# A change to a kernel

A Trainium2 kernel in Tile. Each change is traced through the code before it is run; then its result is given, and at the end why.

## The inputs

From the reference program:

~~~python
D_MODEL = 1024
BATCH = 1
SEQ = 2048
DEPTH = 1
EPS = 1e-6
HG_HEADS = 8
HG_DK = 128
HG_DV = 128
HG_KW = HG_HEADS * HG_DK
HG_WIDTH = HG_HEADS * HG_DV
HG_CHUNK = 64
M2_HEADDIM = 64
M2_WIDTH = D_MODEL
M2_HEADS = M2_WIDTH // M2_HEADDIM
M2_GROUPS = 2
M2_STATE = 128
M2_CONV = 4
M2_CHUNK = 128
M2_CONV_DIM = M2_WIDTH + 2 * M2_GROUPS * M2_STATE
MIX_WIDTH = HG_WIDTH + M2_WIDTH
IN_COLS = 2 * HG_KW + 2 * HG_WIDTH + M2_WIDTH + M2_CONV_DIM + M2_HEADS
kernel_name = "hymba_style_hgrn2_mamba2_hybrid"
_first_inputs = setup_inputs
_narrow_inputs = setup_inputs
~~~

The reference program's inputs, by name, type and shape:

~~~text
x: float32 [1, 2048, 1024]
norm_w: float32 [1, 1024]
w_in: float32 [1, 1024, 6672]
hg_lb_logits: float32 [2, 1024]
hg_norm_w: float32 [1, 1024]
m2_conv_w: float32 [1, 4, 1536]
m2_conv_b: float32 [1, 1536]
m2_dt_bias: float32 [1, 16]
m2_a_log: float32 [1, 16]
m2_d_skip: float32 [1, 16]
m2_norm_w: float32 [1, 1024]
w_out: float32 [1, 2048, 1024]
final_norm_w: float32 [1024]
~~~

## The kernel

This version passes the check below. Parts that the changes do not touch are left out, as marked.

~~~python
from contextlib import ExitStack
import concourse.bass as bass
import concourse.tile as tile
from concourse import mybir
from concourse._compat import with_exitstack
F32 = mybir.dt.float32
F32R = mybir.dt.float32r
I32 = mybir.dt.int32
AF = mybir.ActivationFunctionType
ALU = mybir.AluOpType
AX = mybir.AxisListType
PSUM = bass.MemoryType.PSUM
DRAM = bass.MemoryType.DRAM
P = 128
D = 1024
KT = D // P
S = 2048
TB = 512
NTB = S // TB
WIN = 128
NW = TB // WIN
# ... lines 22 to 24 left out
NCT = 52
PRE = 3
@with_exitstack
def hybrid_layer(ctx, tc, xT, wt, wdt, wout, small, rows, out):
    nc = tc.nc
    V, A, G, T = nc.vector, nc.scalar, nc.gpsimd, nc.tensor
    cp = ctx.enter_context(tc.tile_pool(name="cp", bufs=1))
    wp = ctx.enter_context(tc.tile_pool(name="wp", bufs=2))
    dp = ctx.enter_context(tc.tile_pool(name="dp", bufs=1, space=DRAM))
    pj = ctx.enter_context(tc.tile_pool(name="pj", bufs=2, space=PSUM))
    px = ctx.enter_context(tc.tile_pool(name="px", bufs=6, space=PSUM))
    def bank(name):
        return px.tile([P, TB], F32, tag="mx", name=name)
    ident = cp.tile([P, P], F32, name="ident")
    ones = cp.tile([P, P], F32, name="ones")
    triu = cp.tile([P, P], F32, name="triu")
    G.memset(ones, 1.0)
    G.affine_select(out=ident, in_=ones, pattern=[[-1, P]], compare_op=ALU.is_equal,
                    fill=0.0, base=0, channel_multiplier=1)
# ... lines 44 to 50 stand in the diff
    m2n = sm[:, 32:40]
    cw = sm[:, 40:88].rearrange("p (c j) -> p c j", j=4)
# ... lines 53 to 65 stand in the diff
    wtiles = {}
    state = {"next": 0, "att": 0}
    def w_emit(i):
        c = worder[i]
        raw = wp.tile([P, KT, P], F32, tag="raw", bufs=3, name=f"wr{i}")
        state["wdma"] = nc.sync.dma_start(raw, wt[c])
        hi = wp.tile([P, KT, P], F32R, tag="wh", bufs=5, name=f"wh{i}")
        lo = wp.tile([P, KT, P], F32R, tag="wl", bufs=5, name=f"wl{i}")
        A.copy(hi, raw)
        V.tensor_sub(lo, raw, hi.bitcast(F32))
        wtiles[i] = (hi, lo)
    def w_get(i):
        while state["next"] < min(len(worder), i + PRE):
            w_emit(state["next"])
            state["next"] += 1
# ... lines 81 to 94 stand in the diff
    lb = cp.tile([P, HG], F32, name="lb")
    oml = cp.tile([P, HG], F32, name="oml")
    lmx = cp.tile([P, HG], F32, name="lmx")
    le = cp.tile([P, HG, 2], F32, name="le")
    V.tensor_tensor(lmx, lbl[:, :, 0], lbl[:, :, 1], op=ALU.max)
    for r in range(2):
        V.tensor_tensor(le[:, :, r], lbl[:, :, r], lmx, op=ALU.subtract)
    A.activation(le, le, AF.Exp)
    V.tensor_tensor(lmx, le[:, :, 0], le[:, :, 1], op=ALU.add)
    V.reciprocal(lmx, lmx)
    V.tensor_tensor(lb, le[:, :, 0], lmx, op=ALU.mult)
    V.tensor_scalar(oml, lb, -1.0, 1.0, ALU.mult, ALU.add)
    negA = cp.tile([P, M2H], F32, name="negA")
    A.activation(negA, rw[:, 16:32], AF.Exp)
    V.tensor_scalar(negA, negA, -1.0, None, ALU.mult)
    md32 = cp.tile([P, 32], F32, name="md32")
# ... lines 111 to 115 left out
    for b in (2, 8):
        nb = 32 // b
        bm = cp.tile([P, nb], F32, name=f"bm{b}")
        V.tensor_reduce(bm, md32.rearrange("p (k r) -> p k r", r=b), axis=AX.X, op=ALU.add)
        bm4 = bm.rearrange("p (g j) -> p g j", j=4)
        m = cp.tile([P, nb // 4, 6, b], F32, name=f"mask{b}")
        for slot, blk in enumerate((0, 1, 2, 1, 0, 0)):
            V.tensor_copy(m[:, :, slot, :], bm4[:, :, blk].unsqueeze(2).broadcast_to([P, nb // 4, b]))
        masks[b] = m.bitcast(I32)
    atts = []
    for i in range(2):
        att = cp.tile([P, NW, P], F32, name=f"att{i}")
        V.memset(att, 0.0)
        atts.append(att)
    hgS = cp.tile([P, HG, P], F32, name="hgS")
    m2S = cp.tile([P, 8, P], F32, name="m2S")
    V.memset(hgS, 0.0)
    V.memset(m2S, 0.0)
    hist = cp.tile([P, 12, 3], F32, name="hist")
    V.memset(hist, 0.0)
    rstg = cp.tile([P, NTB, 2, NW], F32, name="rstg")
    V.memset(rstg, 1.0)
# ... lines 138 to 144 stand in the diff
    V.tensor_add(sel, md32[0:32, 0:16], md32[0:32, 16:32])
    mix_d = [[dp.tile([P, TB], F32, name=f"mixd{e}_{t}") for t in range(NTB)] for e in range(16)]
    rg_d = [dp.tile([32, P], F32, name=f"rgd{t}") for t in range(2)]
    cs_d = [dp.tile([NW * M2H, P], F32, name=f"csd{t}") for t in range(NTB)]
    mid = ExitStack()
    hp = mid.enter_context(tc.tile_pool(name="hp", bufs=2))
    mp = mid.enter_context(tc.tile_pool(name="mp", bufs=2))
    KB2 = 512
    SLOTS = {"t1": (KB2, 2), "t2": (KB2, 2), "t3": (768, 2), "t4": (KB2, 2), "t5": (KB2, 1), "t6": (KB2, 1),
             "t7": (KB2, 1), "t8": (KB2, 1), "t9": (KB2, 3), "ta": (KB2, 2), "mb2": (896, 1), "mb8": (896, 1)}
    def slot(tag, shape, name):
        n, bufs = SLOTS[tag]
        t = mp.tile([P, n], F32, tag=tag, bufs=bufs, name=name)
        m = 1
        for z in shape:
            m *= z
        t = t[:, 0:m]
        if len(shape) == 1:
            return t
# ... lines 164 to 210 stand in the diff
        return ps
    def transpose4(dst_ps, src):
        for w in range(NW):
            T.transpose(dst_ps[:, w * P:(w + 1) * P], src[:, w * P:(w + 1) * P], ident)
    n64 = NW * M2H
    def dt_unit(tb, r):
        def p0():
            hh, hl = hts[tb]
            ps = pj.tile([P, TB], F32, tag="pj", name=f"dt{tb}")
            for n in range(2 * KT):
                T.matmul(ps[0:32, :], lhsT=wd[:, n % KT, :], rhs=(hh, hl)[n // KT][:, n % KT, :],
                         start=(n == 0), stop=(n == 2 * KT - 1))
            r["dT"] = slot("t3", [TB], f"dT{tb}")
            A.copy(r["dT"][0:32, :], ps[0:32, :])
        def st(nm, bufs=1):
            return mp.tile([P, NW, M2H], F32, tag=nm, bufs=bufs, name=f"{nm}{tb}")
        def m0():
            dT = r["dT"]
            pn = bank(f"dtn{tb}")
            for w in range(NW):
                T.matmul(pn[:, w * 16:(w + 1) * 16], lhsT=dT[0:32, w * P:(w + 1) * P], rhs=sel,
                         start=True, stop=True)
            bc = lambda a: a.unsqueeze(1).broadcast_to([P, NW, M2H])
            xd, u, s_, s2, pl = st("xd"), st("du"), st("ds"), st("ds2"), st("dpl")
            dt = st("dt", 2)
            V.tensor_tensor(xd, pn[:, :n64].rearrange("p (w h) -> p w h", h=M2H), bc(dtb), op=ALU.add)
# ... lines 237 to 239 left out
            V.tensor_scalar(s_, u, 2.0, None, ALU.add)
# ... lines 241 to 243 left out
            V.tensor_scalar(pl, s2, 2.0 / 17, 2.0 / 15, ALU.mult, ALU.add)
            for c in (13, 11, 9, 7, 5, 3, 1):
                V.tensor_tensor(pl, pl, s2, op=ALU.mult)
                V.tensor_scalar(pl, pl, 2.0 / c, None, ALU.add)
            V.tensor_tensor(pl, pl, s_, op=ALU.mult)
            V.scalar_tensor_tensor(dt, xd, 0.0, pl, op0=ALU.max, op1=ALU.add)
            a = st("xd")
            V.tensor_tensor(a, dt, bc(negA), op=ALU.mult)
            r["dt"], r["a"] = dt, a
        def m1():
            dt = r["dt"]
            pc = bank(f"cs{tb}")
            af = r["a"].rearrange("p w h -> p (w h)")
            T.matmul(pc[:, 0:n64], lhsT=triu, rhs=af, start=True, stop=True)
            T.matmul(pc[:, n64:2 * n64], lhsT=ones, rhs=af, start=True, stop=True)
            cs, ecl, dec = st("cs", 2), st("ecl", 2), st("dec", 2)
            pcv = pc[:, 0:2 * n64].rearrange("p (z w h) -> p z w h", z=2, h=M2H)
            V.tensor_copy(cs, pcv[:, 0])
            V.tensor_tensor(dec, pcv[:, 1], cs, op=ALU.subtract)
            A.activation(ecl, pcv[:, 1], AF.Exp)
            A.activation(dec, dec, AF.Exp)
            V.tensor_tensor(dec, dec, dt, op=ALU.mult)
            pt = bank(f"cst{tb}")
            T.transpose(pt[0:n64, 0:P], cs.rearrange("p w h -> p (w h)"), ident)
            cst = mp.tile([n64, P], F32, tag="cst", bufs=1, name=f"cst{tb}")
# ... lines 269 to 275 stand in the diff
        G.tensor_copy(u[:, 0:3], hist[:, c, :])
        G.tensor_copy(hist[:, c, :], u[:, TB:TB + 3])
        A.activation(dst, u[:, 3:], AF.Identity, bias=cb_[:, c:c + 1], scale=cw[:, c, 3:4])
        for j in (2, 1, 0):
            V.scalar_tensor_tensor(dst, u[:, j:j + TB], cw[:, c, j:j + 1], dst, op0=ALU.mult, op1=ALU.add)
        A.activation(u[:, 3:], dst, AF.Sigmoid)
        G.tensor_tensor(dst, dst, u[:, 3:], op=ALU.mult)
    def bc_unit(tb, g, ws, r):
        nm = f"{g}_{tb}"
        def p0():
            r["BT"] = slot("t5", [TB], f"BT{nm}")
            conv_silu(proj(hts[tb], w_get(ws[0]), f"pB{nm}"), 8 + g, f"B{nm}", r["BT"])
        def p1():
            r["CT"] = slot("t4", [TB], f"CT{nm}")
            conv_silu(proj(hts[tb], w_get(ws[1]), f"pC{nm}"), 10 + g, f"C{nm}", r["CT"])
        def m0():
            BT, CT = r["BT"], r["CT"]
            pB = bank(f"tB{nm}")
            transpose4(pB, BT)
            Bn = mp.tile([P, NW, P], F32, tag="Bn", bufs=2, name=f"Bn{nm}")
            A.copy(Bn.rearrange("p w n -> p (w n)"), pB)
            pc = bank(f"cb{nm}")
            for w in range(NW):
                sl = slice(w * P, (w + 1) * P)
                T.matmul(pc[:, sl], lhsT=BT[:, sl], rhs=CT[:, sl], start=True, stop=True)
            cbT = mp.tile([P, NW, P], F32, tag="cb", bufs=2, name=f"cbT{nm}")
# ... lines 302 to 308 stand in the diff
        csb = mp.tile([P, NW, 2, P], F32, tag="csb", bufs=2, name=f"csb{nm}")
        src = cs_d[tb].rearrange("(w h) t -> w h t", h=M2H)[:, h0:h0 + 2, :]
        nc.sync.dma_start(csb, src.partition_broadcast(P))
        ecs = mp.tile([P, NW, P], F32, tag="ecsT", bufs=2, name=f"ecs{nm}")
        for i in range(2):
            ps_ = slice(64 * i, 64 * i + 64)
            A.activation(ecs[ps_], csb[ps_, :, i, :], AF.Exp)
        for w in range(NW):
            for i in range(2):
                V.tensor_scalar(csb[:, w, i, :], csb[:, w, i, :], dts["cs"][:, w, h0 + i:h0 + i + 1],
                                0.0, ALU.subtract, ALU.min)
        csf = csb.rearrange("p w h t -> p (w h t)")
# ... lines 321 to 332 stand in the diff
        def p1():
            pz = proj(hts[tb], w_get(ws[1]), f"pz{nm}")
# ... lines 335 to 340 stand in the diff
            xn = slot("t6", [TB], f"xn{nm}")
            A.copy(xn, pxn)
            r["xdt"], xdc = slot("mb2", [TB], f"xdt{nm}"), slot("mb8", [TB], f"xdc{nm}")
            V.tensor_tensor(v4(xdc), v4(xn), sc(dts["dec"]), op=ALU.mult)
            V.tensor_tensor(v4(r["xdt"]), v4(xn), sc(dts["dt"]), op=ALU.mult)
# ... lines 346 to 352 stand in the diff
                T.matmul(pS[:, sl], lhsT=bc["Bn"][:, w, :], rhs=xdc[:, sl], start=True, stop=True)
            St = slot("t9", [NW, P], f"mS{nm}")
            prevs = [carry["S"]]
            for w in range(NW):
                dst = m2S[:, ct, :] if (w == NW - 1 and last) else St[:, w, :]
                for i in range(2):
                    sl = slice(i * 64, i * 64 + 64)
                    V.scalar_tensor_tensor(dst[:, sl], prevs[w][:, sl], dts["ecl"][:, w, h0 + i:h0 + i + 1],
                                           pS[:, w * P + i * 64:w * P + i * 64 + 64],
                                           op0=ALU.mult, op1=ALU.add)
                prevs.append(dst)
            carry["S"] = prevs[NW]
            r["prevs"] = prevs
            pd = bank(f"yd{nm}")
            for w in range(NW):
                for i in range(2):
                    T.matmul(pd[64 * i:64 * i + 64, w * P:(w + 1) * P],
                             lhsT=xdt[:, w * P + i * 64:w * P + i * 64 + 64], rhs=csb[:, w, i, :],
                             start=True, stop=True)
            r["y"] = y = slot("t8", [TB], f"y{nm}")
# ... lines 373 to 379 stand in the diff
                T.matmul(po[:, sl], lhsT=prevs[w], rhs=bc["CT"][:, sl], start=True, stop=True)
            t = ecs.rearrange("p w t -> p (w t)")
            V.tensor_tensor(t, po, t, op=ALU.mult)
            V.tensor_tensor(y, y, t, op=ALU.add)
            V.tensor_tensor(y, y, r["sz"], op=ALU.mult)
            nc.sync.dma_start(mix_d[8 + ct][tb], y)
            if c == 0:
                sq["acc"] = slot("ta", [TB], f"sqa{nm}")
                A.activation(sq["acc"], y, AF.Square)
# ... lines 389 to 400 stand in the diff
        by32 = lambda a: a.rearrange("p (w t) -> p w t", t=32)
        def pf():
            f, k = slot("t1", [TB], f"f{nm}"), slot("t2", [TB], f"k{nm}")
            ps = proj(hts[tb], w_get(ws[0]), f"pf{nm}")
            A.activation(f, ps, AF.Sigmoid)
            A.activation(k, ps, AF.Sigmoid, scale=-1.0)
            V.tensor_scalar(f, f, oml[:, hd:hd + 1], lb[:, hd:hd + 1], ALU.mult, ALU.add)
            V.tensor_scalar(k, k, oml[:, hd:hd + 1], None, ALU.mult)
            r["f"], r["k"] = f, k
        def pq():
            r["mvA"] = mvA = slot("t3", [NQ, 48], f"mvA{nm}")
            ps = proj(hts[tb], w_get(ws[1]), f"pq{nm}")
            mq = mvA[:, :, 0:32]
            A.activation(mq, by32(ps), AF.Sigmoid)
            V.tensor_tensor(mq, by32(ps), mq, op=ALU.mult)
        def pv():
            ps = proj(hts[tb], w_get(ws[2]), f"pv{nm}")
            r["vT"] = slot("t5", [TB], f"vT{nm}")
            A.copy(r["vT"], ps)
        def pg():
            ps = proj(hts[tb], w_get(ws[3]), f"pg{nm}")
            r["sg"] = sg = slot("t4", [TB], f"sg{nm}")
            A.activation(sg, ps, AF.Sigmoid)
            V.tensor_tensor(sg, ps, sg, op=ALU.mult)
        def quarters(ps, cols):
            k = r["k"]
            for w in range(NW):
                for j in range(4):
                    Q = 4 * w + j
                    T.matmul(ps[32 * j:32 * j + 32, 48 * w:48 * w + 48], lhsT=k[:, 32 * Q:32 * Q + 32],
                             rhs=cols(Q), start=True, stop=True)
        def m0():
# ... lines 433 to 439 left out
            psA = bank(f"A{nm}")
            quarters(psA, lambda Q: mvA[:, Q, :])
            r["MB2"] = MB2 = slot("mb2", [64, 7, 2], f"MB2_{nm}")
# ... lines 443 to 446 left out
            r["tot"] = tot = mp.tile([P, 256], F32, tag="tot2", bufs=1, name=f"tot2_{nm}")
# ... lines 448 to 450 left out
            r["atq"] = atq = mp.tile([P, NW, 32], F32, tag="atq", bufs=1, name=f"atq{nm}")
            V.tensor_tensor(k2[:, :, 0], k2[:, :, 0], f2[:, :, 1], op=ALU.mult)
            pA = psA[:, 0:192].rearrange("p (w c) -> p w c", w=NW)
            V.tensor_tensor(atq, pA[:, :, 0:32], md32.unsqueeze(1).broadcast_to([P, NW, 32]), op=ALU.mult)
            V.copy_predicated(atq.rearrange("p w (g r) -> p w g r", r=2)[:, :, :, 1],
                              maskPi.unsqueeze(1).broadcast_to([P, NW, 16]), pA[:, :, 32:48])
        def level(b):
# ... lines 458 to 462 left out
            tb_ = lambda j, n: tt[:, :, j].unsqueeze(2).broadcast_to([P, ng, n])
            V.tensor_tensor(mb[:, :, 4, :], mb[:, :, 3, :], tb_(2, b), op=ALU.mult)
            V.tensor_tensor(mb[:, :, 5:7, :], mb[:, :, 2:5:2, :],
                            tt[:, :, 1].unsqueeze(2).unsqueeze(3).broadcast_to([P, ng, 2, b]), op=ALU.mult)
            ps = bank(f"B{b}_{nm}")
            quarters(ps, lambda Q: mb[:, Q * gq:(Q + 1) * gq, 1:7, :].rearrange("p g s r -> p g (s r)"))
            if b == 2:
                r["MB8"] = MB8 = slot("mb8", [16, 7, 8], f"MB8_{nm}")
                nx = MB8[:, :, 0:4, :].rearrange("p g s (j r) -> p g s j r", r=2)
                src = mb.rearrange("p (g s) j r -> p g s j r", s=4)
                t0 = tot.rearrange("p (g s j) -> p g s j", s=4, j=4)[:, :, :, 0]
                A.copy(nx[:, :, :, 0, :], src[:, :, :, 0, :])
# ... lines 475 to 502 left out
        def m1():
            level(2)
        def m2():
# ... lines 506 to 508 left out
            for j in range(4):
                qs = slice(32 * j, 32 * j + 32)
                G.tensor_copy(att[qs, :, qs], r["atq"][qs])
            pvn = bank(f"vn{nm}")
            transpose4(pvn, r["vT"])
            r["v"] = slot("t6", [TB], f"v{nm}")
            A.copy(r["v"], pvn)
        def m3():
            tot, k, qa, att, v = r["tot"], r["k"], r["qa"], r["att"], r["v"]
            ph = bank(f"H{nm}")
            phw = ph[:, 0:384].rearrange("p (w c) -> p w c", w=NW)
            for w in range(NW):
                for i in range(2):
                    o = w * P + 64 * i
                    T.matmul(phw[64 * i:64 * i + 32, w, 0:32], lhsT=k[:, o:o + 32], rhs=qa[:, o + 32:o + 64],
                             start=True, stop=True)
            t32 = tot.rearrange("p (g j) -> p g j", j=2)
            q32 = qa.rearrange("p (g j r) -> p g j r", j=2, r=32)
            k32 = k.rearrange("p (g j r) -> p g j r", j=2, r=32)
            b32 = lambda j: t32[:, :, j].unsqueeze(2).broadcast_to([P, 8, 32])
            V.tensor_tensor(q32[:, :, 1, :], q32[:, :, 1, :], b32(0), op=ALU.mult)
            V.tensor_tensor(k32[:, :, 0, :], k32[:, :, 0, :], b32(1), op=ALU.mult)
            t64 = mp.tile([P, 8], F32, tag="tot64", bufs=1, name=f"tot64_{nm}")
            V.tensor_tensor(t64, t32[:, :, 0], t32[:, :, 1], op=ALU.mult)
            for w in range(NW):
                o = w * P
                T.matmul(phw[0:64, w, 32:96], lhsT=k[:, o:o + 64], rhs=qa[:, o + 64:o + 128], start=True, stop=True)
            t64v = t64.rearrange("p (g j) -> p g j", j=2)
            q64 = qa.rearrange("p (g j r) -> p g j r", j=2, r=64)
            k64 = k.rearrange("p (g j r) -> p g j r", j=2, r=64)
            b64 = lambda j: t64v[:, :, j].unsqueeze(2).broadcast_to([P, NW, 64])
            V.tensor_tensor(k64[:, :, 0, :], k64[:, :, 0, :], b64(1), op=ALU.mult)
            V.tensor_tensor(q64[:, :, 1, :], q64[:, :, 1, :], b64(0), op=ALU.mult)
            r["tw"] = tw = mp.tile([P, NW], F32, tag="totw", bufs=1, name=f"totw_{nm}")
            V.tensor_tensor(tw, t64v[:, :, 0], t64v[:, :, 1], op=ALU.mult)
            A.copy(att[0:32, :, 32:64], phw[0:32, :, 0:32])
            A.copy(att[64:96, :, 96:128], phw[64:96, :, 0:32])
            A.copy(att[0:64, :, 64:128], phw[0:64, :, 32:96])
            pk = bank(f"kT{nm}")
            transpose4(pk, k)
            r["kn"] = slot("t8", [TB], f"kn{nm}")
            A.copy(r["kn"], pk)
        def m4():
            kn, v, tw, qa, att = r["kn"], r["v"], r["tw"], r["qa"], r["att"]
            pS = bank(f"hS{nm}")
            for w in range(NW):
                sl = slice(w * P, (w + 1) * P)
                T.matmul(pS[:, sl], lhsT=kn[:, sl], rhs=v[:, sl], start=True, stop=True)
            St = slot("t9", [NW, P], f"hSt{nm}")
            prevs = [carry["S"]]
            for w in range(NW):
                dst = hgS[:, hd, :] if (w == NW - 1 and last) else St[:, w, :]
                V.scalar_tensor_tensor(dst, prevs[w], tw[:, w:w + 1], pS[:, w * P:(w + 1) * P],
                                       op0=ALU.mult, op1=ALU.add)
                prevs.append(dst)
            carry["S"] = prevs[NW]
            po = bank(f"o{nm}")
            for w in range(NW):
                sl = slice(w * P, (w + 1) * P)
                T.matmul(po[:, sl], lhsT=att[:, w, :], rhs=v[:, sl], start=True, stop=False)
                T.matmul(po[:, sl], lhsT=qa[:, sl], rhs=prevs[w], start=False, stop=True)
            on = slot("ta", [TB], f"on{nm}")
            ss = mp.tile([P, NW], F32, tag="hss", bufs=2, name=f"hss{nm}")
            A.activation(on, po, AF.Square)
            V.tensor_reduce(ss, on.rearrange("p (w e) -> p w e", w=NW), axis=AX.X, op=ALU.add)
            rr = mp.tile([P, NW], F32, tag="hr", bufs=2, name=f"hr{nm}")
            rstd_cols(rr, ss, P)
            r["on"] = on2 = on
            V.tensor_tensor(on2.rearrange("p (w e) -> p w e", w=NW), po.rearrange("p (w e) -> p w e", w=NW),
                            rr.unsqueeze(2).broadcast_to([P, NW, P]), op=ALU.mult)
        def m5():
            sg = r["sg"]
            poT = bank(f"oT{nm}")
# ... lines 582 to 604 stand in the diff
            wslot[key] = len(worder)
            worder.append(c)
        return wslot[key]
    def hg_phase(half):
        out_ = []
        for hd in range(HG):
            carry = {"S": hgS[:, hd, :]}
            ws = [need(half, c) for c in (8 + hd, hd, 16 + hd, 24 + hd)]
            for i in range(2):
                out_.append((hg_unit, (2 * half + i, hd, ws, carry, i == 1, {})))
            if half == 0 and hd in (3, 5):
                out_.append((stats, (2 if hd == 3 else 3,)))
# ... lines 617 to 647 stand in the diff
        def m0():
            pt = bank(f"rgt{half}")
            T.transpose(pt[0:32, 0:P], rstg.rearrange("p a g w -> p (a g w)"), ident)
# ... lines 651 to 733 stand in the diff
    import concourse.bacc as _bacc
    from concourse.bass_utils import run_bass_kernel_spmd as _run
    c = np.ascontiguousarray
    x, w_in, w_out = np.asarray(x), np.asarray(w_in), np.asarray(w_out)
    xT = c(x[0].reshape(NTB, TB, KT, P).transpose(0, 3, 2, 1))
    w = w_in[0]
    wt = c(w[:, :NCT * P].reshape(KT, P, NCT, P).transpose(2, 1, 0, 3))
    wdt = c(w[:, NCT * P:].reshape(KT, P, 16).transpose(1, 0, 2))
    wo = c(w_out[0].reshape(16, P, KT, P))
    pk = lambda a: np.asarray(a).reshape(-1, P).T
    small = c(np.concatenate([
        pk(norm_w[0]),
# ... lines 746 to 751 left out
    rows = c(np.concatenate([np.asarray(m2_dt_bias[0]), np.asarray(m2_a_log[0]), np.asarray(m2_d_skip[0])]))
    arrays = {"xT": xT, "wt": wt, "wdt": wdt, "wout": wo, "small": small, "rows": rows}
    nc = _bacc.Bacc("TRN2", target_bir_lowering=False, num_devices=1)
    args = [nc.dram_tensor(n, a.shape, mybir.dt.from_np(a.dtype), kind="ExternalInput").ap()
            for n, a in arrays.items()]
    args.append(nc.dram_tensor("outT", (NTB, P, KT, TB), F32, kind="ExternalOutput").ap())
    with tile.TileContext(nc) as tc:
        hybrid_layer(tc, *args)
    r = _run(nc, [arrays], core_ids=[0])
    o = r.results[0]["outT"]
    return c(o.transpose(0, 3, 2, 1).reshape(1, S, D))
~~~

## The check

Each version is built for the chip and then run in the instruction-level simulator with its race detector on. The run must end, and the outputs must be finite and agree with the reference within bounds. A version can fail by a data race, a semaphore race, a deadlock, NaN or inf, wrong values, a read of memory that it has not written, or a refusal by the build. The simulator fills memory that was never written with NaN and refuses most reads of bytes that still belong to an earlier tile. Tile gives a tile its slot at its first write; tiles of one tag take their slots in the order in which the code first writes them, while other ready work may be reordered; a deadlock over slots is found when the kernel is built.

## Change 1, to the kernel above

~~~diff
--- before.py
+++ after.py
@@ -44,7 +44,7 @@
     G.affine_select(out=triu, in_=ones, pattern=[[1, P]], compare_op=ALU.is_ge,
                     fill=0.0, base=0, channel_multiplier=-1)
     sm = cp.tile([P, 108], F32, name="sm")
-    nc.sync.dma_start(sm, small)
+    nc.scalar.dma_start(sm, small)
     nw = sm[:, 0:8]
     lbl = sm[:, 8:24].rearrange("p (h r) -> p h r", r=2)
     hgn = sm[:, 24:32]
@@ -53,13 +53,13 @@
     cb_ = sm[:, 88:100]
     fnw = sm[:, 100:108]
     rw = cp.tile([P, 48], F32, name="rw")
-    nc.sync.dma_start(rw, rows.partition_broadcast(P))
+    nc.gpsimd.dma_start(rw, rows.partition_broadcast(P))
     dtb = rw[:, 0:16]
     dsk = cp.tile([P, 8], F32, name="dsk")
     rsk = rows[32:48].rearrange("(c h) -> h c", h=2)
     for i in range(2):
-        nc.sync.dma_start(dsk[64 * i:64 * i + 64, :], rsk[i].partition_broadcast(64))
-    mhalf = cp.tile([P, 8], F32, name="mhalf")
+        nc.gpsimd.dma_start(dsk[64 * i:64 * i + 64, :], rsk[i].partition_broadcast(64))
+    mhalf = cp.tile([P, 1], F32, name="mhalf")
     G.memset(mhalf, -0.5)
     worder = []
     wpos = {}
@@ -81,14 +81,14 @@
         return wtiles[i]
     def rstd_cols(r, ss, n):
         G.tensor_scalar(r, ss, 1.0 / n, EPS, ALU.mult, ALU.add)
-        G.tensor_tensor(r, r, mhalf[:, :NW], op=ALU.pow)
-    def ss_cols(acc, ps):
+        G.tensor_tensor(r, r, mhalf.broadcast_to([P, NW]), op=ALU.pow)
+    def ss_cols(acc, ps, k=0, n=1):
         for w in range(NW):
             T.matmul(ps[:, 2 * w:2 * w + 2], lhsT=acc[:, w * P:(w + 1) * P], rhs=ones[:, 0:2],
-                     start=True, stop=True)
+                     start=(k == 0 and w == 0), stop=(k == n - 1 and w == NW - 1))
         return ps[:, 0:2 * NW].rearrange("p (w r) -> p w r", r=2)[:, :, 0]
     def bcast_cols(r, pool, ps, name):
-        dg = pool.tile([P, NW, P], F32, tag="pacc", bufs=2, name=f"dg_{name}")
+        dg = pool.tile([P, NW, P], F32, tag="dg", bufs=1, name=f"dg_{name}")
         for w in range(NW):
             V.tensor_scalar(dg[:, w, :], ident, r[:, w:w + 1], None, ALU.mult)
         T.matmul(ps, lhsT=ones, rhs=dg.rearrange("p w t -> p (w t)"), start=True, stop=True)
@@ -138,7 +138,7 @@
     rsx = cp.tile([P, NTB, NW], F32, name="rsx")
     wd = cp.tile([P, KT, 32], F32R, name="wd")
     wdr = cp.tile([P, KT, 16], F32, name="wdr")
-    nc.sync.dma_start(wdr, wdt)
+    nc.gpsimd.dma_start(wdr, wdt)
     A.copy(wd[:, :, 0:16], wdr)
     V.tensor_sub(wd[:, :, 16:32], wdr, wd[:, :, 0:16].bitcast(F32))
     sel = cp.tile([32, 16], F32, name="sel")
@@ -164,47 +164,83 @@
         names = "abcd"[:len(shape)]
         return t.rearrange(f"p ({' '.join(names)}) -> p {' '.join(names)}",
                            **{c: v for c, v in zip(names[1:], shape[1:])})
-    def stats(tb):
-        acc = hp.tile([P, TB], F32, tag="pacc", bufs=2, name=f"pacc{tb}")
-        for c in range(4):
-            xr = wp.tile([P, 2, TB], F32, tag="raw", bufs=3, name=f"xa{tb}_{c}")
-            nc.sync.dma_start(xr, xT[tb, :, 2 * c:2 * c + 2, :])
-            A.activation(xr, xr, AF.Square)
-            if c == 0:
-                V.tensor_add(acc, xr[:, 0, :], xr[:, 1, :])
+    hts = {}
+    def first_load(tb, tags):
+        xs = []
+        for tag in tags:
+            k = len(xs)
+            if tag in SLOTS:
+                t = slot(tag, [TB], f"x{tb}_{k}").unsqueeze(1)
+            elif tag == "csb":
+                t = mp.tile([P, 2, TB], F32, tag=tag, bufs=2, name=f"x{tb}_{k}")
             else:
-                for k in range(2):
-                    V.tensor_add(acc, acc, xr[:, k, :])
-        ssv = ss_cols(acc, bank(f"ss{tb}"))
-        ssb = hp.tile([P, NW], F32, tag="ssb", bufs=2, name=f"ssb{tb}")
-        V.tensor_copy(ssb, ssv)
-        rstd_cols(rsx[:, tb, :], ssb, D)
+                t = mp.tile([P, 1, TB], F32, tag=tag, bufs=2, name=f"x{tb}_{k}")
+            n = t.shape[1]
+            nc.sync.dma_start(t, xT[tb, :, k:k + n, :])
+            xs += [t[:, i, :] for i in range(n)]
+        return xs
+    def x_rstd(tb, ssv):
+        r = rsx[:, tb, :]
+        V.tensor_copy(r, ssv)
+        rstd_cols(r, r, D)
+    def stats_pe(tb, xs):
+        ps = bank(f"ss{tb}")
+        for k in range(KT):
+            sq = mp.tile([P, TB], F32, tag="cb", bufs=2, name=f"sq{tb}_{k}")
+            A.activation(sq, xs[k], AF.Square)
+            ssv = ss_cols(sq, ps, k, KT)
+        x_rstd(tb, ssv)
+    def stats(tb, xs=None):
+        acc = hp.tile([P, TB], F32, tag="pacc", bufs=1, name=f"pacc{tb}")
+        if xs is not None:
+            for k in range(KT):
+                if k == 0:
+                    A.activation(acc, xs[k], AF.Square)
+                    continue
+                sq = mp.tile([P, TB], F32, tag="cb", bufs=2, name=f"sq{tb}_{k}")
+                A.activation(sq, xs[k], AF.Square)
+                G.tensor_tensor(acc, acc, sq, op=ALU.add)
+        else:
+            for c in range(4):
+                xr = wp.tile([P, 2, TB], F32, tag="raw", bufs=3, name=f"xa{tb}_{c}")
+                nc.sync.dma_start(xr, xT[tb, :, 2 * c:2 * c + 2, :])
+                A.activation(xr, xr, AF.Square)
+                if c == 0:
+                    V.tensor_add(acc, xr[:, 0, :], xr[:, 1, :])
+                else:
+                    for k in range(2):
+                        V.tensor_add(acc, acc, xr[:, k, :])
+        x_rstd(tb, ss_cols(acc, bank(f"ss{tb}")))
     def after_w():
         return tc.issue_after(state["wdma"].ins) if "wdma" in state else ExitStack()
-    def prep(tb):
+    def prep(tb, xs=None):
         ps = bank(f"hb{tb}")
         bcast_cols(rsx[:, tb, :], hp, ps, f"h{tb}")
-        rs = hp.tile([P, TB], F32, tag="pacc", bufs=2, name=f"prs{tb}")
+        rs = hp.tile([P, TB], F32, tag="pacc", bufs=1, name=f"prs{tb}")
         A.copy(rs, ps)
         hh = hp.tile([P, KT, TB], F32R, tag="hh", name=f"hh{tb}")
         hl = hp.tile([P, KT, TB], F32R, tag="hl", name=f"hl{tb}")
+        E = V if tb == 0 else G
         for c in range(4):
-            xr = wp.tile([P, 2, TB], F32, tag="raw", bufs=3, name=f"xb{tb}_{c}")
-            with after_w():
-                nc.sync.dma_start(xr, xT[tb, :, 2 * c:2 * c + 2, :])
+            if xs is None:
+                xr = wp.tile([P, 2, TB], F32, tag="raw", bufs=3, name=f"xb{tb}_{c}")
+                with after_w():
+                    nc.sync.dma_start(xr, xT[tb, :, 2 * c:2 * c + 2, :])
+                xk = [xr[:, 0, :], xr[:, 1, :]]
+            else:
+                xk = xs[2 * c:2 * c + 2]
             for k in range(2):
                 kk = 2 * c + k
-                V.scalar_tensor_tensor(xr[:, k, :], xr[:, k, :], nw[:, kk:kk + 1], rs,
-                                       op0=ALU.mult, op1=ALU.mult)
-            A.copy(hh[:, 2 * c:2 * c + 2, :], xr)
-            V.tensor_sub(hl[:, 2 * c:2 * c + 2, :], xr, hh[:, 2 * c:2 * c + 2, :].bitcast(F32))
+                V.scalar_tensor_tensor(xk[k], xk[k], nw[:, kk:kk + 1], rs, op0=ALU.mult, op1=ALU.mult)
+                A.copy(hh[:, kk, :], xk[k])
+                E.tensor_tensor(hl[:, kk, :], xk[k], hh[:, kk, :].bitcast(F32), op=ALU.subtract)
         hts[tb] = (hh, hl)
     def proj(h, w, name):
         hh, hl = h
         wh, wl = w
         ps = pj.tile([P, TB], F32, tag="pj", name=name)
         n = 0
-        for a, b in ((wh, hh), (wh, hl), (wl, hh)):
+        for a, b in ((wh, hh), (wl, hh), (wh, hl)):
             for k in range(KT):
                 T.matmul(ps, lhsT=a[:, k, :], rhs=b[:, k, :], start=(n == 0), stop=(n == 23))
                 n += 1
@@ -269,7 +305,7 @@
             A.copy(cst, pt[0:n64, 0:P])
             nc.sync.dma_start(cs_d[tb], cst)
             r.update(cs=cs, ecl=ecl, dec=dec)
-        return [p0], [m0, m1]
+        return [p0], [(2, m0), (4, m1)]
     def conv_silu(ps, c, name, dst):
         u = slot("t3", [TB + 3], f"u_{name}")
         A.copy(u[:, 3:], ps)
@@ -302,7 +338,7 @@
             V.tensor_tensor(cbT, pc.rearrange("p (w t) -> p w t", w=NW),
                             triu.unsqueeze(1).broadcast_to([P, NW, P]), op=ALU.mult)
             r["Bn"], r["cb"] = Bn, cbT
-        return [p0, p1], [m0]
+        return [p0, p1], [(3, m0)]
     def m2_decay(tb, ct, dts, cbT):
         nm = f"{ct}_{tb}"
         h0 = 2 * ct
@@ -321,12 +357,14 @@
         A.activation(csf, csf, AF.Exp)
         V.tensor_tensor(csb, csb, cbT.unsqueeze(2).broadcast_to([P, NW, 2, P]), op=ALU.mult)
         return csb, ecs
-    def m2_unit(tb, g, c, ws, bc, dts, dcy, sq, carry, last, r):
+    def m2_unit(tb, g, c, ws, bcs, dts_, sq, carry, last, r):
         ct = 4 * g + c
+        bc = bcs[tb]
         nm = f"{ct}_{tb}"
         h0 = 2 * ct
         v4 = lambda a: a.rearrange("p (w h e) -> p w h e", w=NW, h=2)
         sc = lambda a: a[:, :, h0:h0 + 2].unsqueeze(3).broadcast_to([P, NW, 2, 64])
+        dts = dts_[tb]
         def p0():
             r["xs"] = slot("t1", [TB], f"xs{nm}")
             conv_silu(proj(hts[tb], w_get(ws[0]), f"px{nm}"), ct, f"x{nm}", r["xs"])
@@ -335,6 +373,8 @@
             r["sz"] = sz = slot("t2", [TB], f"sz{nm}")
             A.activation(sz, pz, AF.Sigmoid)
             V.tensor_tensor(sz, pz, sz, op=ALU.mult)
+            for t in ((tb,) if ct == 0 else (tb, tb + 1) if tb % 2 == 0 else ()):
+                r["dcy"][t] = m2_decay(t, ct, dts_[t], bcs[t]["cb"])
         def m0():
             pxn = bank(f"xn{nm}")
             transpose4(pxn, r["xs"])
@@ -346,7 +386,7 @@
             r["xdc"] = xdc
         def m1():
             xdc, xdt = r["xdc"], r["xdt"]
-            csb, _ = dcy()
+            csb, _ = r["dcy"][tb]
             pS = bank(f"S{nm}")
             for w in range(NW):
                 sl = slice(w * P, (w + 1) * P)
@@ -373,7 +413,7 @@
             V.scalar_tensor_tensor(y, r["xs"], dsk[:, ct:ct + 1], pd, op0=ALU.mult, op1=ALU.add)
         def m2():
             y, prevs = r["y"], r["prevs"]
-            _, ecs = dcy()
+            _, ecs = r["dcy"][tb]
             po = bank(f"yo{nm}")
             for w in range(NW):
                 sl = slice(w * P, (w + 1) * P)
@@ -389,12 +429,12 @@
             else:
                 A.activation(t, y, AF.Square)
                 G.tensor_tensor(sq["acc"], sq["acc"], t, op=ALU.add)
-            if c == 3:
-                ssv = ss_cols(sq["acc"], bank(f"mss{nm}"))
-                ss = mp.tile([P, NW], F32, tag="mss", bufs=2, name=f"mss{nm}")
-                V.tensor_copy(ss, ssv)
-                rstd_cols(rstg[:, tb, g, :], ss, 512)
-        return [p0, p1], [m0, m1, m2]
+        def m3():
+            ssv = ss_cols(sq["acc"], bank(f"mss{nm}"))
+            ss = mp.tile([P, NW], F32, tag="mss", bufs=2, name=f"mss{nm}")
+            V.tensor_copy(ss, ssv)
+            rstd_cols(rstg[:, tb, g, :], ss, 512)
+        return [p0, p1], [(3, m0), (4, m1), (5, m2)] + ([(6, m3)] if c == 3 else [])
     NQ = 4 * NW
     def hg_unit(tb, hd, ws, carry, last, r):
         nm = f"{hd}_{tb}"
@@ -582,23 +622,25 @@
             transpose4(poT, r["on"])
             V.scalar_tensor_tensor(sg, poT, hgn[:, hd:hd + 1], sg, op0=ALU.mult, op1=ALU.mult)
             nc.sync.dma_start(mix_d[hd][tb], sg)
-        return [pf, pq, pv, pg], [m0, m1, m2, m3, m4, m5]
-    hts = {}
-    todo = []
+        return [pf, pq, pv, pg], [(3, m0), (4, m1), (5, m2), (6, m3), (7, m4), (8, m5)]
     pend = []
     count = {"p": 0}
-    def run(unit):
-        ps, ms = unit
-        for p in ps:
-            p()
-            count["p"] += 1
-            flush(count["p"])
-        for i, m in enumerate(ms):
-            pend.append((count["p"] + 1 + i, m))
     def flush(upto):
         while pend and pend[0][0] <= upto:
             pend.pop(0)[1]()
-    wcols, wslot = [], {}
+    def plan(stages, base):
+        pend.extend((base + due, m) for due, m in stages)
+        pend.sort(key=lambda z: z[0])
+    def step(p):
+        p()
+        count["p"] += 1
+        flush(count["p"])
+    def run(unit):
+        ps, ms = unit
+        plan(ms, count["p"])
+        for p in ps:
+            step(p)
+    wslot = {}
     def need(half, c):
         key = (half, c)
         if key not in wslot:
@@ -617,31 +659,30 @@
         return out_
     def m2_phase(half):
         out_ = []
-        tbs = (2 * half, 2 * half + 1)
+        t0, t1 = tbs = (2 * half, 2 * half + 1)
         dts = {tb: {} for tb in tbs}
         for g in range(2):
             ws = [need(half, 48 + g), need(half, 50 + g)]
             bcs, sq = {tb: {} for tb in tbs}, {tb: {} for tb in tbs}
-            for tb in tbs:
-                if g == 0:
-                    out_.append((dt_unit, (tb, dts[tb])))
-                out_.append((bc_unit, (tb, g, ws, bcs[tb])))
-            order = [(c, tb) for c in range(4) for tb in tbs]
-            if half == 0 and g == 1:
-                order = order[:4] + [(2, tbs[0]), (3, tbs[0]), (2, tbs[1]), (3, tbs[1])]
-            carrys = {}
-            for c, tb in order:
+            units = {}
+            for c in range(4):
                 ct = 4 * g + c
                 w2 = [need(half, 40 + ct), need(half, 32 + ct)]
-                carry = carrys.setdefault(c, {"S": m2S[:, ct, :]})
-                cell = {}
-                def dcy(tb=tb, ct=ct, g=g, bcs=bcs, cell=cell):
-                    if "v" not in cell:
-                        cell["v"] = m2_decay(tb, ct, dts[tb], bcs[tb]["cb"])
-                    return cell["v"]
-                out_.append((m2_unit, (tb, g, c, w2, bcs[tb], dts[tb], dcy, sq[tb], carry, tb == tbs[1], {})))
-                if half == 0 and g == 1 and c == 3:
-                    out_.append((prep, (tb + 2,)))
+                carry = {"S": m2S[:, ct, :]}
+                dcy = {}
+                for tb in tbs:
+                    units[c, tb] = (m2_unit, (tb, g, c, w2, bcs, dts, sq[tb], carry, tb == t1, {"dcy": dcy}))
+            pre = {tb: ([(dt_unit, (tb, dts[tb]))] if g == 0 else []) + [(bc_unit, (tb, g, ws, bcs[tb]))]
+                   for tb in tbs}
+            if g == 0:
+                out_ += pre[t0] + [units[0, t0]] + pre[t1] + [units[0, t1]]
+            else:
+                out_ += pre[t0] + pre[t1] + [units[0, t0], units[0, t1]]
+            out_ += [units[1, t0], units[1, t1]]
+            if half == 0 and g == 1:
+                out_ += [units[2, t0], units[3, t0], (prep, (t0 + 2,)), units[2, t1], units[3, t1], (prep, (t1 + 2,))]
+            else:
+                out_ += [units[2, t0], units[2, t1], units[3, t0], units[3, t1]]
         out_.append((rg_store, (half,)))
         return out_
     def rg_store(half):
@@ -651,83 +692,144 @@
             rgs = mp.tile([32, P], F32, tag="cst", bufs=1, name=f"rgs{half}")
             A.copy(rgs, pt[0:32, 0:P])
             nc.sync.dma_start(rg_d[half], rgs)
-        return [], [lambda: None, lambda: None, m0]
+        return [], [(6, m0)]
     jobs = hg_phase(0) + m2_phase(0) + m2_phase(1) + hg_phase(1)
-    stats(0)
-    prep(0)
-    w_get(0)
-    first = True
-    for fn, args in jobs:
+    x0 = first_load(0, ("t1", "t1", "t2", "t2", "t4", "t4", "t6", "t7"))
+    w_emit(0)
+    w_emit(1)
+    state["next"] = 2
+    x1 = first_load(1, ("csb", "csb", "ecsT", "ecsT", "Bn", "Bn"))
+    stats_pe(0, x0)
+    prep(0, x0)
+    for i, (fn, args) in enumerate(jobs[:-2]):
         if fn in (stats, prep):
             fn(*args)
             continue
         run(fn(*args))
-        if first:
-            first = False
-            stats(1)
-            prep(1)
-    flush(1 << 30)
-    mid.close()
-    op = ctx.enter_context(tc.tile_pool(name="op", bufs=2))
-    wos = []
-    def wo_get(e):
-        if e == len(wos):
-            raw = wp.tile([P, KT, P], F32, tag="raw", bufs=3, name=f"wor{e}")
-            nc.sync.dma_start(raw, wout[e])
-            if e < 5:
-                hi = wp.tile([P, KT, P], F32R, tag="wh", bufs=5, name=f"woh{e}")
-                lo = wp.tile([P, KT, P], F32R, tag="wl", bufs=5, name=f"wol{e}")
-            else:
-                hi = op.tile([P, KT, P], F32R, tag="woh", bufs=11, name=f"woh{e}")
-                lo = op.tile([P, KT, P], F32R, tag="wol", bufs=11, name=f"wol{e}")
-            A.copy(hi, raw)
-            V.tensor_sub(lo, raw, hi.bitcast(F32))
-            wos.append((hi, lo))
-        return wos[e]
-    for tb in range(NTB):
-        xo = op.tile([P, KT, TB], F32, tag="xo", bufs=1, name=f"xo{tb}")
-        nc.sync.dma_start(xo, xT[tb])
-        pss = [(pj.tile([P, TB], F32, tag="pj", name=f"po{tb}_{d}") if d < 2 else bank(f"po{tb}_{d}"))
-               for d in range(KT)]
-        for e in range(16):
-            wh, wl = wo_get(e)
-            mr = op.tile([P, TB], F32, tag="mr", bufs=2, name=f"mr{tb}_{e}")
-            nc.sync.dma_start(mr, mix_d[e][tb])
+        if i == 0:
+            stats(1, x1)
+            prep(1, x1)
+    (pa, ma), (pb, mb_) = [fn(*args) for fn, args in jobs[-2:]]
+    plan(ma, count["p"])
+    plan(mb_, count["p"] + 3)
+    for p in (pa[0], pa[1], pa[2], pb[0], pb[1], pb[2], pa[3], pb[3]):
+        step(p)
+    wos = {}
+    def wo_get(e, pool, bufs):
+        raw = wp.tile([P, KT, P], F32, tag="raw", bufs=3, name=f"wor{e}")
+        nc.sync.dma_start(raw, wout[e])
+        hi = pool.tile([P, KT, P], F32R, tag="wh", bufs=bufs, name=f"woh{e}")
+        lo = pool.tile([P, KT, P], F32R, tag="wl", bufs=bufs, name=f"wol{e}")
+        A.copy(hi, raw)
+        V.tensor_sub(lo, raw, hi.bitcast(F32))
+        wos[e] = (hi, lo)
+    mixes, rgbs = {}, {}
+    def mix_get(tb, e):
+        mr = wp.tile([P, 2, TB], F32, tag="raw", bufs=3, name=f"mr{tb}_{e}")
+        for i in range(2):
+            nc.sync.dma_start(mr[:, i, :], mix_d[e + i][tb])
+        if e >= 8:
             if e in (8, 12):
                 rgb = op.tile([P, NW, P], F32, tag="rgb", bufs=2, name=f"rgb{tb}_{e}")
                 r0 = (tb * 2 + (e - 8) // 4) * NW
                 nc.sync.dma_start(rgb, rg_d[tb // 2][r0:r0 + NW, :].partition_broadcast(P))
-            if e >= 8:
-                V.scalar_tensor_tensor(mr, mr, m2n[:, e - 8:e - 7], rgb.rearrange("p w t -> p (w t)"),
+                rgbs[tb] = rgb.rearrange("p w t -> p (w t)")
+            for i in range(2):
+                V.scalar_tensor_tensor(mr[:, i, :], mr[:, i, :], m2n[:, e - 8 + i:e - 7 + i], rgbs[tb],
                                        op0=ALU.mult, op1=ALU.mult)
-            mh = op.tile([P, TB], F32R, tag="mh", bufs=4, name=f"mh{tb}_{e}")
-            ml = op.tile([P, TB], F32R, tag="ml", bufs=4, name=f"ml{tb}_{e}")
-            A.copy(mh, mr)
-            V.tensor_sub(ml, mr, mh.bitcast(F32))
-            for d in range(KT):
-                for n, (a, b) in enumerate(((wh, mh), (wh, ml), (wl, mh))):
-                    T.matmul(pss[d], lhsT=a[:, d, :], rhs=b, start=(e == 0 and n == 0), stop=(e == 15 and n == 2))
-        acc = op.tile([P, TB], F32, tag="oacc", bufs=1, name=f"oacc{tb}")
-        for d in range(KT):
-            V.tensor_tensor(xo[:, d, :], pss[d], xo[:, d, :], op=ALU.add)
-            if d == 0:
-                A.activation(acc, xo[:, 0, :], AF.Square)
-            else:
-                sq = op.tile([P, TB], F32, tag="osq", bufs=1, name=f"osq{tb}_{d}")
-                A.activation(sq, xo[:, d, :], AF.Square)
-                V.tensor_add(acc, acc, sq)
-        ssv = ss_cols(acc, pss[KT - 1])
-        ssb = op.tile([P, NW], F32, tag="ossb", bufs=2, name=f"ossb{tb}")
-        V.tensor_copy(ssb, ssv)
+        mh = wp.tile([P, 2, TB], F32R, tag="wh", bufs=5, name=f"mh{tb}_{e}")
+        ml = wp.tile([P, 2, TB], F32R, tag="wl", bufs=5, name=f"ml{tb}_{e}")
+        A.copy(mh, mr)
+        V.tensor_sub(ml, mr, mh.bitcast(F32))
+        for i in range(2):
+            mixes[tb, e + i] = (mh[:, i, :], ml[:, i, :])
+    def out_mm(tb, e, ds_):
+        wh, wl = wos[e]
+        mh, ml = mixes[tb, e]
+        for d in ds_:
+            for n, (a, b) in enumerate(((wh, mh), (wl, mh), (wh, ml))):
+                T.matmul(pss[d], lhsT=a[:, d, :], rhs=b, start=(e == 0 and n == 0), stop=(e == 15 and n == 2))
+    def acc_bank(tb, d):
+        return pj.tile([P, TB], F32, tag="pj", name=f"po{tb}_{d}") if d < 2 else bank(f"po{tb}_{d}")
+    pss = {d: acc_bank(0, d) for d in range(5)}
+    early = range(5)
+    def early_step(e):
+        if e % 2 == 0:
+            mix_get(0, e)
+        wo_get(e, wp, 5)
+        out_mm(0, e, early)
+    for e in range(3):
+        step(lambda e=e: early_step(e))
+    flush(1 << 30)
+    mid.close()
+    op = ctx.enter_context(tc.tile_pool(name="op", bufs=2))
+    xos, accs = {}, {}
+    def finish_a(tb):
+        finish_r(tb, ss_cols(accs[tb], bks[tb]))
+    def finish_r(tb, ssv):
         r = op.tile([P, NW], F32, tag="or", bufs=2, name=f"or{tb}")
-        rstd_cols(r, ssb, D)
-        bcast_cols(r, op, pss[KT - 1], f"f{tb}")
+        V.tensor_copy(r, ssv)
+        rstd_cols(r, r, D)
+        accs[tb] = r
+    def finish_b(tb):
+        ps, xo = bks[tb], xos[tb]
+        bcast_cols(accs[tb], op, ps, f"f{tb}")
         rs = op.tile([P, TB], F32, tag="ors", bufs=1, name=f"ors{tb}")
-        A.copy(rs, pss[KT - 1])
+        A.copy(rs, ps)
         for d in range(KT):
             V.scalar_tensor_tensor(xo[:, d, :], xo[:, d, :], fnw[:, d:d + 1], rs, op0=ALU.mult, op1=ALU.mult)
             if d % 2 == 1:
                 nc.sync.dma_start(out[tb, :, d - 1:d + 1, :], xo[:, d - 1:d + 1, :])
+    bks = {}
+    for tb in range(NTB):
+        if tb:
+            pss = {d: acc_bank(tb, d) for d in range(KT)}
+        else:
+            pss.update({d: acc_bank(0, d) for d in range(5, KT)})
+            for e in range(3):
+                out_mm(0, e, range(5, KT))
+        for e in range(16):
+            if tb == 0 and e < 3:
+                continue
+            if e % 2 == 0:
+                mix_get(tb, e)
+            if e not in wos:
+                wo_get(e, op, 13)
+            out_mm(tb, e, range(KT))
+            if tb and e == 2:
+                finish_a(tb - 1)
+            if tb and e == 4:
+                finish_b(tb - 1)
+            if e == 6:
+                xos[tb] = op.tile([P, KT, TB], F32, tag="xo", bufs=1, name=f"xo{tb}")
+                nc.sync.dma_start(xos[tb], xT[tb])
+        xo = xos[tb]
+        lastb = tb == NTB - 1
+        bks[tb] = pss[0] if lastb else pss[KT - 1]
+        if not lastb:
+            accs[tb] = op.tile([P, TB], F32, tag="oacc", bufs=1, name=f"oacc{tb}")
+        for d in range(KT):
+            V.tensor_tensor(xo[:, d, :], pss[d], xo[:, d, :], op=ALU.add)
+            sq = op.tile([P, TB], F32, tag="osq", bufs=2, name=f"osq{tb}_{d}")
+            if lastb:
+                A.activation(sq, xo[:, d, :], AF.Square)
+                ssv = ss_cols(sq, bks[tb], d, KT)
+                A.activation(xo[:, d, :], xo[:, d, :], AF.Copy, scale=fnw[:, d:d + 1])
+            elif d == 0:
+                A.activation(accs[tb], xo[:, 0, :], AF.Square)
+            else:
+                A.activation(sq, xo[:, d, :], AF.Square)
+                V.tensor_add(accs[tb], accs[tb], sq)
+    finish_r(tb, ssv)
+    bcast_cols(accs[tb], op, bks[tb], f"f{tb}")
+    rs = op.tile([P, TB], F32, tag="ors", bufs=1, name=f"ors{tb}")
+    A.copy(rs, bks[tb])
+    for d in range(KT):
+        if d % 3 == 2:
+            G.tensor_tensor(xo[:, d, :], xo[:, d, :], rs, op=ALU.mult)
+        else:
+            V.tensor_tensor(xo[:, d, :], xo[:, d, :], bks[tb], op=ALU.mult)
+        (nc.sync, nc.scalar)[d % 2].dma_start(out[tb, :, d, :], xo[:, d, :])
 def kernel(x, norm_w, w_in, hg_lb_logits, hg_norm_w, m2_conv_w, m2_conv_b, m2_dt_bias,
            m2_a_log, m2_d_skip, m2_norm_w, w_out, final_norm_w):
     import numpy as np
~~~

### Trace

1. The diff, in its order:
- `sm` loads from the scalar queue; `rw`, `dsk` and `wdr` load from gpsimd. `mhalf` shrinks to [P,1].
- `rstd_cols` broadcasts `mhalf`; `ss_cols` gets k, n and one start/stop pair; `dg` has its own tag.
- `first_load`, `x_rstd` and `stats_pe` are new; `stats`/`prep` can take preloaded x; `hl` for tb>0 goes to gpsimd; the `proj` terms are reordered.
- Stages carry due numbers; `m2_decay` moves into `m2_unit.p1`; `m3` is split off.
- `plan`/`step` replace the old `run`; the m2 order changes; the last two hg units interleave.
- Output: weights 0..2 and mixes sit in tags `wh`/`wl`, five banks start early, finishing is delayed, and the last block has its own tail.

2. `ss_cols`: only k=0, w=0 has start. That clears the written bits of the whole 2 KiB bank on the written quadrants, as the Trainium skill's PSUM page states. For k=0, w=1..3 write columns 2-3, 4-5 and 6-7 with bits clear and overwrite. For k=1..7 all eight columns add. With n=1 the same first pass suffices. Both callers with n=KT give the bank to nothing else meanwhile. Sums are right.

3. `rstd_cols(r, r, D)` is in place on SBUF, after `V.tensor_copy(r, ssv)` takes the data out of PSUM, so gpsimd touches no PSUM. `mhalf.broadcast_to([P, NW])` reads one written column with step 0.

4. `first_load`: x0 has eight one-chunk tiles, tags t1,t1,t2,t2,t4,t4,t6,t7, within their bufs 2,2,2,1,1. x1: csb 2+2, ecsT 1+1, Bn 1+1 = 8 chunks at k = 0,2,4,5,6,7. Sizes match the tags: 1024 floats for csb, 512 for the others. The last readers are in `prep(0, x0)` and `prep(1, x1)`. Job 0 needs t1 only after a projection of `hts[0]`, so no cycle forms. `stats` uses tag "cb" with bufs 2, before any cbT.

5. `pacc` with bufs=1: prs0, pacc1, prs1, pacc2, pacc3, prs2, prs3. Each is last read before the next is written.

6. hg dues, base b: pf,pq,pv,pg at b+1..b+4, m0..m5 at b+3..b+8. m0 runs after pv and needs f, k, mvA: present. m2 needs vT, m5 needs sg: present. The next unit's pv (b+7) rewrites t5 after m2 (b+5). At b+7, m4 precedes the next m0, since the sort is stable and m4 was planned first.

7. m2 start, base c: dt.p0 c+1; bc.p0 c+2 then dt.m0; bc.p1 c+3; unit.p0 c+4 then dt.m1 and bc.m0; unit.p1 c+5 calls `m2_decay`, which reads `dts["cs"]` and `bcs["cb"]`, both set at c+4. For t1: dt.m1 and bc.m0 run at c+9, decay at c+10. With g=1: bc(t1).m0 is due c'+5, flushed after unit(0,t0).p0; p1 at c'+6 decays both blocks. Every key exists.

8. Is t5 (one buffer) a deadlock for g=1? bc(t1).p0 writes BT before the flush that runs bc(t0).m0. The transposes and score matmuls that read the old BT need only a bank and BT/CT; none waits for the new BT. They are other ready work and can go first. No cycle.

9. `csb`/`ecsT` have two buffers, and unit(c,t0).p1 writes two of each, except for ct == 0, where it writes one. The t1 copy waits for m1/m2 of (c-1,t1), later in code. Those stages need banks, St, y and their own csb, none behind the new decay. Special order in half 0, g=1: (2,t0) A, (2,t1) B, (3,t0) A, (3,t1) A. The last waits for unit(3,t0).m1/m2, later in code, which need projections from `hts[0]`, weights already emitted, their carry, their own decay, slots and banks, none of them behind the last. Closed again by reordering.

10. Other m2 slots, base b: xs b+1 to m1 b+4, third xs b+5. sz b+2 to m2 b+5, third b+6. xdt m0 b+3 to m1 b+4, next b+5. y m1 to m2, next b+6. CT(t0) of g=1 comes at c'+2, old last read c'+1; CT(t1) c'+4 against c'+3. `rg_store` runs at b+8, after m3 at b+6.

11. Weight rings: after unit(3,t0) five `wh` tiles x..x+4 are live and x+5 waits for x. `prep(2)` cycles four `raw` tiles through the two other slots while raw x+5 is held. x is freed by unit(2,t1).p0, which does not need prep(2). No cycle. `hh2` reuses hh0, last read by unit(3,t0).p1.

12. Last hg pair, base N: ma at N+3..N+8, mb at N+6..N+11. pb2 writes vT at N+6, ma2 read it at N+5. At N+6, mb0 rewrites `tot2`, which ma1 last read at N+4. `t6`: mb2 N+8 after ma4 N+7. sg is present for ma5 and mb5. Where `qa` gets its slot is left out; from m1 on it would come at N+7 after ma4, and an earlier allocation cannot be judged. Carry order is ma4 then mb4.

13. Early output: `acc_bank(0, d)` for d<5 takes both pj and three mx banks; all projections are coded earlier, and mb3..mb5 have three mx banks for H, kT, hS, o, oT, each released soon. The `wh` tiles mh0, woh0, woh1, mh2, woh2 fill five. After `out_mm(0, e, range(5, KT))` mh0 frees for the pair at e=4. `mix_get(0,2)` also supplies e=3. Weights 3..15 are 13 tiles, matching bufs=13.

14. tb≥1: po_7 needs the sixth mx slot, still held by `bks[tb-1]` until `finish_b`, coded after e=4. Could that lock? Matmuls to d=7 wait, holding the mixes of e=0..3, and `mix_get(tb,4)` waits for them. `finish_a` and `finish_b` need accs, the `or` tile, dg, rs, the old xo and the old bank, and nothing from the new block. They proceed, release the bank, and all drains. xo is reallocated at e=6, after `finish_b` stored it.

15. Last block: `ss_cols(sq, bks[tb], d, KT)` starts in pss[0] after the add read it. Then `tensor_copy(r, ssv)`, then the broadcast overwrites it. xo is scaled by fnw through ScalarE, after Square read it, and multiplied by rstd from `rs` (gpsimd, SBUF) or the bank (vector). Legal. The ScalarE copy and VectorE reads share a bank; Tile serializes such pairs. `osq{tb}_0` stays unwritten for tb<3 and unread too.

16. Space, per partition: op holds xo 16 KiB, wh+wl 104, rgb 4, oacc 2, osq 4, ors 2, dg 2 = 134 KiB; the old op held about 138. hp falls slightly. Queue changes: plain copies are legal on scalar and gpsimd. `E.tensor_tensor` on gpsimd has SBUF operands only.

17. No fault found. The riskiest new access is po_7 of the next block waiting on the old finishing bank; it closes on `bcast_cols(accs[tb], op, ps, ...)` and `A.copy(rs, ps)` needing nothing from the new block. Left-out risks are the `qa` slot in the last pair and the double decay's reliance on reordering. The forecast is a pass, with a slot deadlock as the main alternative.

Verdict before the run: it passes the check (chance of passing: 80 in 100).

### Result

The version passed the check.

## Why change 1 passed

A near version deadlocked:

~~~text
DeadlockException: Deadlock detected!
Tile wh5_482 (needed by I-484, InstTensorCopy from kernel.py::74) is waiting for a slot of tag 'wh' of pool 'wp' (bufs=5); all of that tag's slots are held by wh0_235, wh1_241, wh2_353, wh3_389, wh4_422.
Tile wr8_1035 (needed by I-1036, InstDMACopy from kernel.py::71) is waiting for a slot of tag 'raw' of pool 'wp' (bufs=3); all of that tag's slots are held by wr5_480, wr6_893, wr7_971.
Tile MB2_0_0_471 (needed by I-472, InstTensorTensor from kernel.py::479) is waiting for a slot of tag 'mb2' of pool 'mp' (bufs=1); all of that tag's slots are held by x1_0_245.
[cut]
~~~

From that version to this one (the hunks that bear on the fault; 6 others are left out):

~~~diff
--- before.py
+++ after.py
@@ -168,22 +168,29 @@
     def first_load(tb, tags):
         xs = []
-        for k, tag in enumerate(tags):
-            t = slot(tag, [TB], f"x{tb}_{k}")
-            nc.sync.dma_start(t, xT[tb, :, k, :])
-            xs.append(t)
+        for tag in tags:
+            k = len(xs)
+            if tag in SLOTS:
+                t = slot(tag, [TB], f"x{tb}_{k}").unsqueeze(1)
+            elif tag == "csb":
+                t = mp.tile([P, 2, TB], F32, tag=tag, bufs=2, name=f"x{tb}_{k}")
+            else:
+                t = mp.tile([P, 1, TB], F32, tag=tag, bufs=2, name=f"x{tb}_{k}")
+            n = t.shape[1]
+            nc.sync.dma_start(t, xT[tb, :, k:k + n, :])
+            xs += [t[:, i, :] for i in range(n)]
         return xs
-    def ss_to_rstd(tb, ssv):
-        ssb = hp.tile([P, NW], F32, tag="ssb", bufs=2, name=f"ssb{tb}")
-        V.tensor_copy(ssb, ssv)
-        rstd_cols(rsx[:, tb, :], ssb, D)
+    def x_rstd(tb, ssv):
+        r = rsx[:, tb, :]
+        V.tensor_copy(r, ssv)
+        rstd_cols(r, r, D)
     def stats_pe(tb, xs):
         ps = bank(f"ss{tb}")
         for k in range(KT):
-            sq = hp.tile([P, TB], F32, tag="pacc", bufs=2, name=f"sq{tb}_{k}")
+            sq = mp.tile([P, TB], F32, tag="cb", bufs=2, name=f"sq{tb}_{k}")
             A.activation(sq, xs[k], AF.Square)
             ssv = ss_cols(sq, ps, k, KT)
-        ss_to_rstd(tb, ssv)
+        x_rstd(tb, ssv)
     def stats(tb, xs=None):
-        acc = hp.tile([P, TB], F32, tag="pacc", bufs=2, name=f"pacc{tb}")
+        acc = hp.tile([P, TB], F32, tag="pacc", bufs=1, name=f"pacc{tb}")
         if xs is not None:
             for k in range(KT):
@@ -692,5 +699,5 @@
     w_emit(1)
     state["next"] = 2
-    x1 = first_load(1, ("mb2", "mb8", "t8", "ta", "ta", "t9", "t9", "t9"))
+    x1 = first_load(1, ("csb", "csb", "ecsT", "ecsT", "Bn", "Bn"))
     stats_pe(0, x0)
     prep(0, x0)
~~~

The place that could most easily break is the home of `x1`. `prep(1, x1)`, its last reader, stands after `run` of job 0, whose four projections already flush m0 and m1.

In the near version `first_load(1, ("mb2", "mb8", ...))` put x1_0 in tag `mb2`, bufs=1. The message says `MB2_0_0_471` waits for that slot, held by `x1_0_245`. The rest of the loop is likely this. m1 writes bank B2 only from MB2. Banks of tag `mx` are first written in code order, so banks ss1 and hb1 must follow B2. `prep(1, x1)` needs hb1 to free x1_0. The two remaining lines of the message fit as consequences: the first weights stay held for the block-1 unit, which needs `hts[1]`, so wh5 waits and wr5 keeps its raw slot.

The line `first_load(1, ("csb", "csb", "ecsT", "ecsT", "Bn", "Bn"))` prevents it. Printed users of those tags are the Mamba stages, all coded after `prep(1, x1)`. The deciding rule, slot at first write and code order within a tag, is the check's; the held slot is the message's. Whether the `mb8`, `t8`, `ta` or `t9` uses would also lock is not run separately.

On a chip. No chip run of this version is shown, and a pass in the simulator leaves that open.

The trace in hindsight. Step 4 decided it, by naming `prep(1, x1)` as last reader and listing csb, ecsT and Bn. Its closing reason, "Job 0 needs t1 only after a projection", covers x0; it never sets x1 against job 0's m0 and m1, which run before `prep(1, x1)`. So the real risk was left without its closing line, and step 17 ranked po_7 first. The recount: eight x1 chunks, 13 weights, 134 against 138 KiB hold. Step 12 rested partly on a left-out line (where `qa` gets its slot); the pass settles the build there, and the reordering assumed in steps 8 and 9.

To carry over. When preloaded data borrows a tag with few buffers, list every tile of that tag coded before the data's last reader. Check also whether that reader needs another tag, such as a PSUM bank, whose earlier tile waits for the borrowed slot.
